# A change to a kernel

A Trainium2 kernel in raw Bass for eight cores. Each change is traced through the code before it is run; then its result is given, and at the end why.

## The inputs

From the reference program:

~~~python
D_MODEL = 1024
BATCH = 8
SEQ = 4096
DEPTH = 1
N_META = 16
SWA_HEADS = 8
SWA_KV_HEADS = 2
SWA_HEAD_DIM = 64
SWA_WIDTH = SWA_HEADS * SWA_HEAD_DIM
SWA_KV_WIDTH = SWA_KV_HEADS * SWA_HEAD_DIM
WINDOW = 128
GLA_HEADS = 4
GLA_WIDTH = D_MODEL - SWA_WIDTH
GLA_V_DIM = GLA_WIDTH // GLA_HEADS
GLA_K_DIM = GLA_V_DIM // 2
GLA_K_WIDTH = GLA_HEADS * GLA_K_DIM
GLA_GATE_RANK = 16
GLA_TAU = 16.0
GLA_CHUNK = 64
D_FF = ((8 * D_MODEL + 3 * 256 - 1) // (3 * 256)) * 256
LN_EPS = 1e-5
RMS_EPS = 1e-6
ALPHA = (2.0 * DEPTH) ** 0.25
BETA = (8.0 * DEPTH) ** -0.25
IN_SPLITS = (SWA_WIDTH, SWA_KV_WIDTH, SWA_KV_WIDTH,
             GLA_K_WIDTH, GLA_K_WIDTH, GLA_WIDTH,
             GLA_WIDTH, GLA_GATE_RANK)
D_IN = int(sum(IN_SPLITS))
NEG_INF = -1e30
def setup_inputs(seed: int = 0) -> dict:
    key = jax.random.key(seed)
    ks = jax.random.split(key, 20)
    f32 = jnp.float32
    nrm = lambda k, shape, s: jax.random.normal(k, shape, dtype=f32) * s
    col_scale = np.ones((D_IN,), dtype=np.float32)
    off = np.concatenate([[0], np.cumsum(IN_SPLITS)])
    col_scale[off[2]:off[3]] = BETA
    col_scale[off[5]:off[6]] = BETA
    return {
        "x": nrm(ks[0], (BATCH, SEQ, D_MODEL), 1.0),
        "meta_tokens": nrm(ks[1], (N_META, D_MODEL), 1.0),
        "ln_in_g": 1.0 + nrm(ks[2], (D_MODEL,), 0.02),
        "ln_in_b": nrm(ks[3], (D_MODEL,), 0.02),
        "w_in": nrm(ks[4], (DEPTH, D_MODEL, D_IN), D_MODEL ** -0.5) * jnp.asarray(col_scale),
        "b_in": nrm(ks[5], (DEPTH, D_IN), 0.02),
        "w_gate_lr2": nrm(ks[6], (DEPTH, GLA_GATE_RANK, GLA_K_WIDTH), GLA_GATE_RANK ** -0.5),
        "b_gate_lr2": nrm(ks[7], (DEPTH, GLA_K_WIDTH), 0.1),
        "attn_sinks": nrm(ks[8], (DEPTH, SWA_HEADS), 0.5),
        "gla_norm_g": 1.0 + nrm(ks[9], (DEPTH, GLA_V_DIM), 0.02),
        "w_out": nrm(ks[10], (DEPTH, D_MODEL, D_MODEL), BETA * D_MODEL ** -0.5),
        "ln1_g": 1.0 + nrm(ks[11], (DEPTH, D_MODEL), 0.02),
        "ln1_b": nrm(ks[12], (DEPTH, D_MODEL), 0.02),
        "w_ffn_gate": nrm(ks[13], (DEPTH, D_MODEL, D_FF), D_MODEL ** -0.5),
        "w_ffn_up": nrm(ks[14], (DEPTH, D_MODEL, D_FF), D_MODEL ** -0.5),
        "w_ffn_down": nrm(ks[15], (DEPTH, D_FF, D_MODEL), BETA * D_FF ** -0.5),
        "ln2_g": 1.0 + nrm(ks[16], (DEPTH, D_MODEL), 0.02),
        "ln2_b": nrm(ks[17], (DEPTH, D_MODEL), 0.02),
    }
~~~

## The kernel

This version passes the check below. Parts that the changes do not touch are left out, as marked.

~~~python
import numpy as np
from contextlib import ExitStack
import ml_dtypes
import concourse.bass as bass
import concourse.mybir as mybir
from concourse.bass_utils import run_bass_kernel_spmd
F32 = mybir.dt.float32
BF16 = mybir.dt.bfloat16
AF = mybir.ActivationFunctionType
ALU = mybir.AluOpType
D = 1024
NM = 16
DFF = 2816
NFC = DFF // 128
ALPHA = 2.0 ** 0.25
LN_EPS = 1e-5
RMS_EPS = 1e-6
TB = 512
LN8 = float(np.log(0.125))
NS = 5
NWI, NWD = 9, 11
C_TRI, C_Q, C_K, C_QG, C_KG, C_GLR, C_GN, C_SINK, C_NH, C_EPS = 0, 128, 136, 138, 140, 142, 143, 144, 152, 156
NC32 = 160
B_ID, B_CUR, B_PREV, B_ONE, B_ONEM = 0, 128, 256, 384, 448
NC16 = 512
V_GLA, V_SWA, V_R = 0, 512, 640
def host_consts():
    bf = ml_dtypes.bfloat16
    j = np.arange(128)[:, None]
    i = np.arange(128)[None, :]
    c = {}
    c16 = np.zeros((128, NC16), np.float32)
# ... lines 33 to 43 left out
    for h in range(8):
        qrows[0, h, :] = slopes[h]
        qrows[1, h, :] = -slopes[h] * np.tile(a, TB // 128)
# ... lines 47 to 50 left out
    kb[0, :, :] = np.tile(a, 5)[None, :]
    kb[2, :, :] = (np.arange(640) // 128)[None, :]
    c["kbrows"] = kb.astype(bf)
    km = np.ones((4, 2, 32, 16), np.float32)
    km[0] = (np.arange(16) - 16.0)[None, None, :]
    km[2] = (1.0 - 4.0 * (np.arange(32) // 4))[None, :, None]
    c["kmrows"] = km.astype(bf)
    return c
def front_steps(b):
    s = [(("k", b, 0), 1.8), (("vs", b, 0), 2.0), (("gl", b, 0), 1.8), (("q", b, 0), 1.8), (("q", b, 1), 1.8)]
    s += [(("lg", b, 0), 1.0), (("lg", b, 1), 1.0), (("sp", b, 0), 0.0), (("q", b, 2), 1.8), (("q", b, 3), 1.8)]
    s += [(("cu", b, 0), 1.0), (("cu", b, 1), 1.0)]
    s += [(("qg", b, 0), 1.8), (("qg", b, 1), 1.8), (("kg", b, 0), 1.8), (("kg", b, 1), 1.8)]
    s += [(("vg", b, 0), 3.6), (("vg", b, 1), 3.6), (("rg", b, 0), 3.6), (("rg", b, 1), 3.6)]
    return s
def tile_steps(b, j):
    half = ("half", 0, 0)
    s = [("sc", b, 2 * j), half, half, ("mk", b, 2 * j), ("kt", b, j), ("am", b, j), half]
    s += [("ot", b, j - 1)] if j > 0 else []
    s += [half, ("pv", b, 2 * j), half]
    s += [("op", b, j - 1), ("n1", b, j - 1)] if j > 0 else []
    s += [("sc", b, 2 * j + 1), half, ("mk", b, 2 * j + 1), ("o", b, j), half]
    s += [("m1", b, j - 1)] if j > 0 else []
    s += [half, ("og", b, j), ("pv", b, 2 * j + 1), half]
    return s
def end_steps(b, nblk, dn):
    nxt = b + 1 < nblk
    d = [[dn[n]] if dn else [] for n in range(22)]
    n0 = lambda kind, j: [(kind, b + 1, j)] if nxt else []
    s = [("c1", b, 0), ("c1", b, 1), ("ot", b, 3)] + d[0] + d[1] + [("op", b, 3), ("n1", b, 3)] + d[2]
    s += d[3] + [("t1", b, 0)] + d[4] + [("m1", b, 3), ("c1", b, 2)] + d[5] + [("t1", b, 1)] + n0("ln", 0) + d[6] + d[7]
    s += [("c1", b, 3), ("t1", b, 2)] + n0("m0", 0) + d[8] + n0("c0", 0) + d[9] + d[10] + [("t1", b, 3)] + n0("t0", 0) + d[11] + n0("ln", 1)
    s += d[12] + n0("m0", 1) + d[13] + n0("c0", 1) + n0("ln", 2) + d[14] + n0("t0", 1)
    s += d[15] + n0("m0", 2) + n0("ln", 3) + d[16] + n0("c0", 2) + d[17] + n0("m0", 3) + d[18] + n0("t0", 2)
    s += d[19] + n0("c0", 3) + d[20] + d[21] + n0("t0", 3)
    return s
def first_order(nblk):
    casts = [("cf", 0, i) for i in range(NFC + NWD)]
    e = lambda *kinds: [(k[:2], 0, int(k[2:])) for k in kinds]
    n0 = lambda kind, j: [(kind, 1, j)] if nblk > 1 else []
    order = [("set", 0, 0)] + e("ln0", "ln1", "m00", "c00", "ln2", "m01", "t00", "c01", "ln3", "m02", "t01", "c02", "ml0", "m03",
                                "t02", "lo0", "c03", "t03")
    steps = [("xl", 1, j) for j in range(4)] if nblk > 1 else []
    steps += [step for step, _ in front_steps(0)][:12]
    steps += e("sc0", "qg0", "mk0", "sc1", "qg1", "mk1", "pv0", "sc2", "kg0", "mk2", "pv1", "sc3", "kg1", "mk3", "pv2", "sc4", "vg0")
    steps += e("mk4", "pv3", "sc5", "vg1", "mk5", "pv4") + n0("ln", 0) + e("sc6", "rg0", "mk6", "pv5") + n0("m0", 0)
    steps += e("sc7", "kt0", "am0", "rg1", "mk7", "pv6") + [("o", 0, 0)]
    steps += e("kt1", "am1", "og0", "pv7", "ot0") + [("o", 0, 1)] + e("kt2", "am2", "og1", "op0", "n10", "ot1") + [("o", 0, 2)]
    steps += e("kt3", "am3", "og2", "m10", "op1", "c10", "n11", "ot2") + [("o", 0, 3)] + e("og3", "m11", "op2", "t10", "c11", "n12")
    steps += e("ot3", "m12", "op3", "t11", "c12", "n13", "t12", "m13", "c13", "t13")
    for n, step in enumerate(steps):
        order.append(step)
        if n >= 20 and n % 4 == 0:
            order += casts[:1]
            casts = casts[1:]
    return order, casts
def spread(order, casts):
    out, n, need = [], 0, {("gu", i): ("cf", 0, i) for i in range(NFC)}
    need.update({("wd", i): ("cf", 0, NFC + i) for i in range(NWD)})
    for step in order:
        kind, b, i = step
        if kind in ("gg", "gp", "dn"):
            c = need[CHUNK[kind](i)]
            while c in casts:
                out.append(casts.pop(0))
        out.append(step)
        n += 1 if n or kind == "gg" else 0
        if casts and n and n % 4 == 0:
            out.append(casts.pop(0))
    return out
def step_order(nblk):
    order, casts = first_order(nblk)
    for b in range(nblk):
        if b == 1:
            order = spread(order, casts)
        halves = [(kind, b, f) for f in range(NFC) for kind in ("gg", "gp")]
        dn = [("dn", b, i) for i in range(22)]
        norms = [(kind, b - 1, j) for j in range(4) for kind in ("n2", "m2")] if b > 0 else []
        if b + 1 == nblk:
            for n, step in enumerate(halves + dn):
                order += [step] + (norms[:1] if n % 3 == 2 else [])
                norms = norms[1:] if n % 3 == 2 else norms
            for j in range(4):
                order += [("dt", b, j)] + [(kind, b, j) for kind in ("n2", "m2")]
            continue
        early = 6
        if b == 0:
            for j in range(4):
                order += [("ln", 1, j)] if j > 0 else []
                order += [halves.pop(0)]
                order += ([("m0", 1, j)] if j > 0 else []) + [("c0", 1, j), halves.pop(0), ("t0", 1, j)]
            early = 0
        else:
            order += [halves.pop(0), halves.pop(0)]
        front = front_steps(b + 1)
        total, at, most = sum(w for _, w in front), 0.0, early
        for n, (step, w) in enumerate(front):
            order.append(step)
            at += w
            order += norms[:1]
            norms = norms[1:]
            while early > max(0.0, most - most * at / total):
                order.append(halves.pop(0))
                early -= 1
        order += [("xl", b + 2, j) for j in range(4)] if b + 2 < nblk else []
        for j in range(4):
            for step in tile_steps(b + 1, j):
                order.append(halves.pop(0) if step[0] == "half" else step)
        order += halves + end_steps(b + 1, nblk, dn)
    return order if nblk > 1 else spread(order, casts)
CHUNK = {"k": lambda i: ("wi", 0), "vs": lambda i: ("wi", 0), "q": lambda i: ("wi", 1 + i // 2), "qg": lambda i: ("wi", 3),
         "kg": lambda i: ("wi", 4), "vg": lambda i: ("wi", 5 + i), "rg": lambda i: ("wi", 7 + i), "gg": lambda i: ("gu", i),
         "gp": lambda i: ("gu", i),
         "dn": lambda i: ("wd", i // 2)}
NBANK = {"lo": 1, "k": 1, "vs": 1, "gl": 1, "lg": 1, "cu": 1, "q": 1, "qg": 1, "kg": 1, "vg": 2, "rg": 2, "kt": 1, "am": 1,
         "o": 2, "ot": 1, "op": 2, "t0": 1, "t1": 1, "sc": 3, "pv": 1}
NBANK_META = {"k": 1, "vs": 1, "gl": 1, "lg": 1, "cu": 1, "kg": 2, "vg": 1, "rg": 1}
def weight_plan(order):
    number, chunks, last = {}, [], []
    for step in order:
        kind, b, i = step
        if kind in CHUNK:
            key = (b,) + CHUNK[kind](i)
            if key[0] == 0 and key[1] == "wi" and key[2] >= 5:
                continue
            if key not in number:
                number[key] = len(chunks)
                chunks.append(key)
                last.append(step)
            last[number[key]] = step
    return number, chunks, last
def bank_plan(order):
    banks, n = {}, 0
    for step in order:
        kind, b, i = step
        k = NBANK.get(kind, 0)
        if kind in NBANK_META and b == 0 and (kind not in ("lg", "cu", "kg") or i == 1) and (kind != "rg" or i == 0):
            k += NBANK_META[kind]
        banks[step] = [(n + m) % 4 for m in range(k)]
        n += k
    return banks
def numbered(order, kinds):
    return {step: n for n, step in enumerate(s for s in order if s[0] in kinds)}
class Waits:
    def __init__(self, engine):
        self.engine, self.met = engine, {}
    def wait_ge(self, s, v):
        if v > self.met.get(s.name, 0):
            self.engine.wait_ge(s, v)
            self.met[s.name] = v
def build(nblk):
    S = nblk * TB
    nc = bass.Bass("TRN2", target_bir_lowering=False, dynamic_dma_scratch_size=4096)
    di = lambda n, s, d=F32: nc.dram_tensor(n, s, d, kind="ExternalInput").ap()
    x = di("x", [S, D])
    meta = di("meta_tokens", [NM, D])
    lnv = di("lnv", [6, D])
    w_in = di("w_in", [NWI, 128, 2048])
    w_glr = di("w_glr", [128, 128])
    c32 = di("c32", [128, NC32])
# ... lines 211 to 219 left out
    out = nc.dram_tensor("out", [S, D], F32, kind="ExternalOutput").ap()
    wi_s = nc.dram_tensor("wi_s", [NWI, 128, 2048], BF16).ap()
    gu_s = nc.dram_tensor("gu_s", [NFC, 128, 2048], BF16).ap()
    wd_s = nc.dram_tensor("wd_s", [NWD, 128, 2048], BF16).ap()
    order = step_order(nblk)
    wnum, wchunks, wlast = weight_plan(order)
    banks = bank_plan(order)
    lnn = numbered(order, ("ml", "ln", "n1", "n2"))
    htn = numbered(order, ("c0", "c1"))
    for step, n in numbered(order, ("t0", "t1")).items():
        assert htn[("c" + step[0][1],) + step[1:]] == n
    wslot = lambda step: wnum[(step[1],) + CHUNK[step[0]](step[2])]
    tok = lambda b, j: 4 * (b % 3) + j
    with ExitStack() as es:
        sb = lambda n, s, d: es.enter_context(nc.sbuf_tensor(n, s, d))
        WS = [sb(f"WS{i}", [128, 2048], BF16) for i in range(NS)]
        W_OUT = sb("W_OUT", [128, 8, D], BF16)
        WGL = sb("WGL", [128, 8, 16], BF16)
        LNC = sb("LNC", [128, 6, D], F32)
        BTOK = sb("BTOK", [128, 1152], F32)
# ... lines 240 to 242 left out
        TOK = [sb(f"TOK{i}", [128, D], F32) for i in range(12)]
        HB = [sb(f"HB{i}", [128, D], BF16) for i in range(2)]
        HT0 = sb("HT0", [128, 8, TB], BF16)
        HMT = sb("HMT", [128, 8, 16], BF16)
        HT1 = sb("HT1", [128, 8, TB], BF16)
        QST = sb("QST", [128, 8, TB], BF16)
        KST = sb("KST", [128, 2, 640], BF16)
        VS = sb("VS", [128, 5, 2, 65], BF16)
        KMT = sb("KMT", [128, 2, 32, 16], BF16)
        VM = sb("VM", [128, 2, 65], BF16)
        PT = [sb(f"PT{i}", [128, 2, TB], BF16) for i in range(2)]
        PTM = sb("PTM", [128, 2, TB], BF16)
        RDEN = sb("RDEN", [128, 2, 4], F32)
        AT = sb("AT", [128, NFC, TB], BF16)
        SGF = [sb(f"SGF{i}", [128, TB], F32) for i in range(2)]
        GLR = sb("GLR", [32, TB], F32)
        GLRM = sb("GLRM", [32, 16], F32)
        GE = sb("GE", [128, 4, 256], F32)
        G32 = sb("G32", [128, 4, TB], F32)
        EBL = sb("EBL", [128, 2, 2, 4], F32)
        QTZ = sb("QTZ", [128, 4, TB], BF16)
        KTT = sb("KTT", [128, 2, TB], BF16)
        VG = sb("VG", [128, 4, TB], BF16)
        KH = sb("KH", [128, 2, 128], BF16)
        AM = sb("AM", [128, 4, 128], BF16)
        U = sb("U", [128, 2, 128], F32)
        SBF = sb("SBF", [128, 2, 128], BF16)
        OGB = sb("OGB", [128, TB], BF16)
        OSB = sb("OSB", [128, 4, TB], BF16)
        OT = [sb(f"OT{i}", [128, 8, 128], BF16) for i in range(2)]
        SQJ = sb("SQJ", [128, TB], BF16)
        SS = sb("SS", [128, 2, 4], F32)
        LNS = [sb(f"LNS{i}", [128, 16], F32) for i in range(4)]
        PB = [es.enter_context(nc.psum_tensor(f"PB{i}", [128, 512], F32)) for i in range(8)]
        PH = [p[:].bitcast(BF16) for p in PB]
        EB1 = G32[:, 0:2, :]
        EB2 = G32[:, 2:4, :]
        TH = [GE[:, 2 * i:2 * i + 2, :] for i in range(2)]
        WX = [AT[:, 4 * i:4 * i + 4, :].rearrange("p a b -> p (a b)") for i in range(4)]
        WOF = TOK[8:12]
        HM = HT1[:].rearrange("p a b -> p (a b)").bitcast(F32)
        XM = HM[0:16, 0:1024]
        GEM = HM[0:16, 1024:1280]
        EB2M = HM[:, 1280:1312].rearrange("p (k t) -> p k t", k=2)
        KTM = HM[:, 1312:1328].bitcast(BF16).rearrange("p (k t) -> p k t", k=2)
        KHM = HM[0:16, 1328:1456].bitcast(BF16)
        VGM = HM[0:16, 1456:1712].bitcast(BF16)
        IDB = C16[:, B_ID:B_ID + 128]
        TRI = C32[:, C_TRI:C_TRI + 128]
        MCUR = C16[:, B_CUR:B_CUR + 128]
        MPREV = C16[:, B_PREV:B_PREV + 128]
        bias = lambda c, rows=slice(0, 128): C32[rows, c:c + 1]
        sem = lambda n: es.enter_context(nc.semaphore(n))
# ... lines 296 to 300 left out
        m_cast = [sem(f"m_cast{i}") for i in range(6)]
        m_wc = [sem(f"m_wc{i}") for i in range(NWI)]
        m_wb = [sem(f"m_wb{i}") for i in range(NWI)]
        m_meta = sem("m_meta")
        (p_meta, p_ht, p_k, p_vs, p_gl, p_lg, p_cu, p_q, p_qg, p_kg, p_vg, p_rg, p_kt, p_a, p_o, p_u, p_ot, p_op,
         p_sc, p_pv, p_gu, p_dn, p_dt) = (sem(n) for n in (
            "p_meta", "p_ht", "p_k", "p_vs", "p_gl", "p_lg", "p_cu", "p_q", "p_qg", "p_kg", "p_vg", "p_rg", "p_kt", "p_a",
            "p_o", "p_u", "p_ot", "p_op", "p_sc", "p_pv", "p_gu", "p_dn", "p_dt"))
        (a_set, a_meta, a_hb, a_ht, a_kp, a_k, a_glr, a_ge, a_sp, a_cu, a_q, a_tg, a_kh, a_sq, a_ot, a_pt, a_ptm, a_sg) = (
            sem(n) for n in ("a_set", "a_meta", "a_hb", "a_ht", "a_kp", "a_k", "a_glr", "a_ge", "a_sp", "a_cu", "a_q", "a_tg", "a_kh",
                             "a_sq", "a_ot", "a_pt", "a_ptm", "a_sg"))
        (d_set, d_meta, d_ls, d_lv, d_lt, d_lo, d_vp, d_vs, d_qg, d_kg, d_vg, d_r, d_rg, d_am, d_u, d_sbf, d_og, d_rd, d_ost,
         d_h1, d_sg, d_at, d_hr, d_pt) = (sem(n) for n in (
# ... lines 314 to 316 left out
        NDSET = 8
# ... lines 318 to 320 left out
        def _(sp):
            on = Waits(sp)
            def load_weights(n):
                b, name, i = wchunks[n]
                if n >= NS:
                    kind, lb, li = wlast[n - NS]
                    if n < 2 * NS:
                        on.wait_ge(m_wb[n - NS], 16)
                    if kind in ("vs", "kg") and lb == 0:
                        on.wait_ge(p_meta, {"vs": 3, "kg": 8}[kind])
                    elif kind == "vs":
                        on.wait_ge(p_vs, lb + 1)
                    elif kind == "q":
# ... lines 334 to 340 left out
                    elif kind == "rg":
                        on.wait_ge(p_rg, 4 * lb + 2 * li + 2)
                    elif kind == "gp":
                        on.wait_ge(p_gu, 2 * (lb * NFC + li) + 2)
                    elif kind == "dn":
                        on.wait_ge(p_dn, lb * 22 + li + 1)
# ... lines 347 to 354 left out
            for step in order:
                kind, b, i = step
                if kind == "set":
                    sp.dma_start(out=XM, in_=meta).then_inc(m_meta, 16)
                    sp.dma_start(out=C32[:], in_=c32).then_inc(m_c32, 16)
                    sp.dma_start(out=C16[:], in_=c16).then_inc(m_c16, 16)
                    sp.dma_start(out=LNC[:, 0, :], in_=lnv[0].partition_broadcast(128)).then_inc(m_ln0, 16)
                    sp.dma_start(out=LNC[:, 1, :], in_=lnv[1].partition_broadcast(128)).then_inc(m_ln0, 16)
                    for j in range(4):
                        sp.dma_start(out=TOK[j][:], in_=x[j * 128:(j + 1) * 128, :]).then_inc(m_x[j], 16)
                    sp.dma_start(out=WG2[:], in_=wg2).then_inc(m_wg2, 16)
                    sp.dma_start(out=BTOK[:], in_=btok.partition_broadcast(128)).then_inc(m_btok, 16)
                    on.wait_ge(g_set, 3)
                    sp.dma_start(out=QST[64:68, :, :], in_=qrows).then_inc(m_aug, 16)
                    sp.dma_start(out=KST[64:68, :, :], in_=kbrows).then_inc(m_aug, 16)
                    sp.dma_start(out=KMT[64:68, :, :, :], in_=kmrows).then_inc(m_aug, 16)
                elif kind == "xl":
                    s = tok(b, i)
                    if b == 1:
                        on.wait_ge(m_wc[NWI - 1], 16)
                    if b >= 3:
                        on.wait_ge(m_out[s], 16 * (b // 3))
                    if b == 2:
                        on.wait_ge(a_set, 7)
                    t = 4 * b + i
                    sp.dma_start(out=TOK[s][:], in_=x[t * 128:(t + 1) * 128, :]).then_inc(m_x[s], 16)
                elif kind in CHUNK and b == 0 and CHUNK[kind](i) == ("wi", kept):
                    c = kept
                    on.wait_ge(m_wc[c], 16)
                    sp.dma_start(out=wi_s[c], in_=WS[c][:] if c < NS else WX[c - NS]).then_inc(m_wb[c], 16)
                    kept += 1
                    if kept == NWI:
                        for k in range(4, 6):
                            sp.dma_start(out=LNC[:, k, :], in_=lnv[k].partition_broadcast(128)).then_inc(m_ln2, 16)
                elif kind in CHUNK and (b,) + CHUNK[kind](i) in wnum and wslot(step) == loaded:
                    load_weights(loaded)
                    loaded += 1
            for s in range(12):
                on.wait_ge(m_out[s], 16 * ((nblk - 1 - s // 4) // 3 + 1))
        @block.gpsimd
        def _(pool):
            on = Waits(pool)
            def cast(c, o, a):
                if c >= 6:
                    on.wait_ge(m_cast[c % 6], 16 * (c // 6))
                pool.dma_start(out=o, in_=a).then_inc(m_cast[c % 6], 16)
            def cast_in(c):
                pool.dma_start(out=WS[c][:] if c < NS else WX[c - NS], in_=w_in[c]).then_inc(m_wc[c], 16)
            for step in order:
                kind, b, i = step
                T = 4 * b + i
                if kind == "set":
                    pool.memset(QST[64:128, :, :], 0.0).then_inc(g_set, 1)
                    pool.memset(KST[64:128, :, :], 0.0).then_inc(g_set, 1)
                    pool.memset(KMT[64:128, :, :, :], 0.0).then_inc(g_set, 1)
                    on.wait_ge(g_set, 3)
                    on.wait_ge(m_x[1], 16)
                    cast_in(0)
                    pool.dma_start(out=WGL[:].rearrange("p k n -> p (k n)"), in_=w_glr).then_inc(m_wgl, 16)
                elif kind == "pv" and b == 0:
                    on.wait_ge(p_pv, i + 1)
                elif kind == "cf":
                    if i < NFC:
                        cast(i, gu_s[i], w_gu[i])
                    else:
                        cast(i, wd_s[i - NFC], w_fd[i - NFC])
                elif kind in ("ml", "ln", "n1", "n2"):
                    n = lnn[step]
                    L = LNS[n % 4][0:16] if kind == "ml" else LNS[n % 4]
                    on.wait_ge(m_c32, 16)
                    on.wait_ge(d_lv, n + 1)
                    pool.tensor_tensor(out=L[:, 14:15], in0=L[:, 14:15], in1=C32[0:L.shape[0], C_NH:C_NH + 1],
                                       op=ALU.pow).then_inc(g_rs, 1)
                    if kind == "ln" and b == 0:
                        cast_in(2 * i + 1)
                        cast_in(2 * i + 2)
                        if i == 3:
# ... lines 432 to 444 left out
        def _(pe):
            on = Waits(pe)
            freed = {}
            def bank(k, s, v):
                if k in freed:
                    on.wait_ge(*freed[k])
                freed[k] = (s, v)
                return PB[k]
            def weights(step):
                kind, b, i = step
                if (b,) + CHUNK[kind](i) not in wnum:
                    c = CHUNK[kind](i)[1]
                    on.wait_ge(m_wc[c], 16)
                    return WX[c - NS]
                n = wslot(step)
                if n < NS:
                    on.wait_ge(m_wc[n], 16)
                    return WS[n]
                on.wait_ge(m_ws[n % NS], 16 * (n // NS))
                return WS[n % NS]
            def mm_group(o, pairs):
                n = len(pairs)
                for idx, (l, r) in enumerate(pairs):
                    ins = pe.matmul(o, lhsT=l, rhs=r, start=(idx == 0), stop=(idx == n - 1))
                return ins
            for step in order:
                kind, b, i = step
                T = 4 * b + i
                tc = slice(i * 128, (i + 1) * 128)
                bk = banks[step]
                if kind in ("k", "vs", "q", "qg", "kg", "vg", "rg", "gl"):
                    on.wait_ge(a_ht, htn[("c0", b, 3)] + 1)
                if kind == "lo":
                    on.wait_ge(m_c16, 16)
                    on.wait_ge(a_meta, 1)
                    bank(bk[0], a_meta, 2)
                    for kk in range(8):
                        ins = pe.transpose(out=PH[bk[0]][:, kk * 16:(kk + 1) * 16], in_=HB[1][0:16, kk * 128:(kk + 1) * 128],
                                           identity=IDB[0:16, 0:16])
                    ins.then_inc(p_meta, 1)
                elif kind in ("t0", "t1"):
                    n = htn[("c" + kind[1], b, i)]
                    on.wait_ge(m_c16, 16)
                    on.wait_ge(a_hb, n + 1)
                    bank(bk[0], a_ht, n + 1)
                    for kk in range(8):
                        ins = pe.transpose(out=PH[bk[0]][:, kk * 128:(kk + 1) * 128], in_=HB[n % 2][:, kk * 128:(kk + 1) * 128],
                                           identity=IDB)
                    ins.then_inc(p_ht, 1)
                elif kind == "k":
                    W = weights(step)
# ... lines 496 to 501 left out
                elif kind == "vs":
                    W = weights(step)
# ... lines 504 to 519 left out
                elif kind == "lg":
# ... lines 521 to 528 left out
                    if b == 0 and i == 1:
                        on.wait_ge(a_meta, 5)
                        o = bank(bk[1], a_meta, 6)
                        pe.matmul(o[0:16, 0:256], lhsT=GLRM[:, :], rhs=WG2[:, :], start=True, stop=True).then_inc(p_meta, 1)
                elif kind == "cu":
                    on.wait_ge(m_c32, 16)
# ... lines 535 to 547 left out
                elif kind == "q":
                    W = weights(step)
# ... lines 550 to 552 left out
                elif kind in ("qg", "kg"):
                    W = weights(step)
# ... lines 555 to 568 left out
                elif kind in ("vg", "rg"):
                    W = weights(step)
                    for m in range(2):
# ... lines 572 to 577 left out
                        ins.then_inc(p_vg if kind == "vg" else p_rg, 1)
                    if b == 0 and kind == "vg":
                        o = bank(bk[2], d_meta, 3 + i)
                        mm_group(o[0:16, 0:256], [(HMT[:, kk, :], W[:, kk * 256:(kk + 1) * 256]) for kk in range(8)]).then_inc(p_meta, 1)
                    elif b == 0 and i == 0:
                        on.wait_ge(a_meta, 10)
                        on.wait_ge(d_meta, 4)
                        o = bank(bk[2], d_meta, 5)
                        for h in range(4):
                            p, r = h // 2, 64 * (h % 2)
                            ins = pe.matmul(o[r:r + 64, p * 128:(p + 1) * 128], lhsT=KHM[:, p * 128 + r:p * 128 + r + 64],
                                            rhs=VGM[:, h * 128:(h + 1) * 128], start=True, stop=True)
                        ins.then_inc(p_meta, 1)
                elif kind == "kt":
                    on.wait_ge(d_kg, 2 * b + 2)
                    bank(bk[0], a_kh, T + 1)
                    for p in range(2):
                        ins = pe.transpose(out=PH[bk[0]][:, p * 128:(p + 1) * 128], in_=KTT[:, p, tc], identity=IDB)
                    ins.then_inc(p_kt, 1)
                elif kind == "am":
                    on.wait_ge(d_qg, 2 * b + 2)
                    o = bank(bk[0], d_am, T + 1)
                    for p in range(2):
                        ins = pe.matmul(o[:, p * 256:(p + 1) * 256], lhsT=KTT[:, p, tc], rhs=QTZ[:, 2 * p:2 * p + 2, tc],
                                        start=True, stop=True)
                    ins.then_inc(p_a, 1)
                elif kind == "o":
# ... lines 605 to 608 left out
                    for h in range(4):
                        pe.matmul(o[:, h * 128:(h + 1) * 128], lhsT=AM[:, h, :], rhs=VG[:, i, h * 128:(h + 1) * 128],
                                  start=True, stop=False)
                        ins = pe.matmul(o[:, h * 128:(h + 1) * 128], lhsT=QTZ[:, h, tc], rhs=SBF[:, h // 2, :],
                                        start=False, stop=True)
                    ins.then_inc(p_o, 1)
                    on.wait_ge(a_kh, T + 1)
                    o = bank(bk[1], d_u, T + 1)
                    for h in range(4):
                        p, r = h // 2, 64 * (h % 2)
                        ins = pe.matmul(o[r:r + 64, p * 128:(p + 1) * 128], lhsT=KH[:, p, r:r + 64],
                                        rhs=VG[:, i, h * 128:(h + 1) * 128], start=True, stop=True)
                    ins.then_inc(p_u, 1)
                elif kind == "ot":
                    on.wait_ge(d_ost, 2 * T + 2)
                    on.wait_ge(d_og, T + 1)
                    bank(bk[0], a_ot, T + 1)
                    for h in range(4):
                        pe.transpose(out=PH[bk[0]][:, h * 128:(h + 1) * 128], in_=OSB[:, i, h * 128:(h + 1) * 128], identity=IDB)
                    for h in range(4):
                        ins = pe.transpose(out=PH[bk[0]][:, 512 + h * 128:640 + h * 128], in_=OGB[:, h * 128:(h + 1) * 128],
                                           identity=IDB)
                    ins.then_inc(p_ot, 1)
                elif kind == "op":
                    on.wait_ge(m_wout, 16)
                    on.wait_ge(a_set, 7)
                    on.wait_ge(a_ot, T + 1)
                    for hf in range(2):
                        o = bank(bk[hf], d_h1, 2 * T + hf + 1)
                        mm_group(o[:, :], [(OT[i % 2][:, kk, :], W_OUT[:, kk, hf * 512:(hf + 1) * 512])
                                           for kk in range(8)]).then_inc(p_op, 1)
                elif kind == "sc":
                    n, j, k = 8 * b + i, i // 2, i % 2
                    t = 4 * b + j
                    qv = QST[:, 4 * k:4 * k + 4, j * 128:(j + 1) * 128]
                    n0 = 2 * n - min(n, 2)
                    on.wait_ge(m_aug, 48)
                    on.wait_ge(a_q, 8 * b + 8)
                    on.wait_ge(a_k, 2 * b + 2)
                    on.wait_ge(a_meta, 4)
                    o = bank(bk[0], a_pt, n0 + 1)
                    pe.matmul(o[:, :], lhsT=KST[:, k, 128 + 128 * j:256 + 128 * j], rhs=qv, start=True,
                              stop=True).then_inc(p_sc, 1)
                    if t > 0:
                        o = bank(bk[1], a_pt, n0 + 2)
                        pe.matmul(o[:, :], lhsT=KST[:, k, 128 * j:128 + 128 * j], rhs=qv, start=True,
                                  stop=True).then_inc(p_sc, 1)
                    o = bank(bk[2], a_ptm, n + 1)
                    pe.matmul(o[0:16, :], lhsT=KMT[:, k, t, :], rhs=qv, start=True, stop=True).then_inc(p_sc, 1)
                elif kind == "pv":
                    n, j, k = 8 * b + i, i // 2, i % 2
                    t = 4 * b + j
                    n0 = 2 * n - min(n, 2)
                    on.wait_ge(d_pt, n + 1)
                    on.wait_ge(a_ptm, n + 1)
                    on.wait_ge(d_vs, b + 1)
                    on.wait_ge(d_meta, 1)
                    on.wait_ge(d_set, NDSET)
                    pb = bank(bk[0], d_ost, n + 1)
                    for g in range(4):
                        o, gc = pb[:, g * 65:(g + 1) * 65], slice(g * 128, (g + 1) * 128)
                        pe.matmul(o, lhsT=PT[k][:, 0, gc], rhs=VS[:, j + 1, k, :], start=True, stop=False)
                        if t > 0:
                            pe.matmul(o, lhsT=PT[k][:, 1, gc], rhs=VS[:, j, k, :], start=False, stop=False)
                        ins = pe.matmul(o, lhsT=PTM[:, k, gc], rhs=VM[:, k, :], start=False, stop=True)
                    ins.then_inc(p_pv, 1)
                elif kind == "gg":
                    n = b * NFC + i
                    W = weights(step)
                    on.wait_ge(a_ht, htn[("c1", b, 3)] + 1)
                    o = bank(4 + 2 * (i % 2), d_sg, n + 1)
                    mm_group(o[:, :], [(W[:, kk * 128:(kk + 1) * 128], HT1[:, kk, :]) for kk in range(8)]).then_inc(p_gu, 1)
                elif kind == "gp":
                    n = b * NFC + i
                    W = weights(step)
                    o = bank(5 + 2 * (i % 2), d_at, n + 1)
                    mm_group(o[:, :], [(W[:, 1024 + kk * 128:1024 + (kk + 1) * 128], HT1[:, kk, :]) for kk in range(8)]).then_inc(p_gu, 1)
                elif kind == "dn":
                    n, hf, s = b * 22 + i, i // 11, i % 11
                    if b + 1 == nblk and i >= 12:
                        continue
                    W = weights(step)
                    own = 0 if b + 1 == nblk and hf == 1 else 4
                    on.wait_ge(d_at, b * NFC + 2 * s + 2)
                    for j in range(4):
                        for sub in range(2):
                            fc = 2 * s + sub
                            w0 = (i % 2) * 1024 + sub * 512
                            if fc == 0:
                                bank(own + j, d_hr, 8 * b + 4 * hf + j + 1)
                            ins = pe.matmul(PB[own + j][:, :], lhsT=AT[:, fc, j * 128:(j + 1) * 128], rhs=W[:, w0:w0 + 512],
                                            start=(fc == 0), stop=(fc == NFC - 1))
                    ins.then_inc(p_dn, 1)
                elif kind == "dt":
                    for m in range(12, 22):
                        W = weights(("dn", b, m))
                        for sub in range(2):
                            fc = 2 * (m - 11) + sub
                            w0 = (m % 2) * 1024 + sub * 512
                            ins = pe.matmul(PB[i][:, :], lhsT=AT[:, fc, tc], rhs=W[:, w0:w0 + 512], start=False, stop=(fc == NFC - 1))
                    ins.then_inc(p_dt, 1)
        @block.scalar
        def _(act):
            on = Waits(act)
            for step in order:
                kind, b, i = step
                T = 4 * b + i
                bk = banks[step]
                if kind == "lo":
                    on.wait_ge(d_lo, lnn[("ml", 0, 0)] + 1)
# ... lines 719 to 725 left out
                    act.activation(out=C32[32:33, C_SINK:C_SINK + 8], in_=C32[32:33, C_SINK:C_SINK + 8], func=AF.Exp).then_inc(a_set, 1)
                elif kind in ("c0", "c1"):
                    n = htn[step]
                    on.wait_ge(d_lo, lnn[("ln" if kind == "c0" else "n1", b, i)] + 1)
                    on.wait_ge(p_ht, n - 1)
                    if n >= 3:
                        on.wait_ge(p_meta, 1)
                    act.activation(out=HB[n % 2][:], in_=TOK[tok(b, i)][:], func=AF.Copy).then_inc(a_hb, 1)
                elif kind in ("t0", "t1"):
                    n = htn[("c" + kind[1], b, i)]
                    dst = HT0 if kind == "t0" else HT1
# ... lines 737 to 739 left out
                elif kind == "k":
                    on.wait_ge(p_k, b + 1)
                    if b > 0:
                        on.wait_ge(a_k, 2 * b)
                        act.activation(out=KST[0:64, :, 0:128], in_=KST[0:64, :, 512:640], func=AF.Copy).then_inc(a_kp, 1)
                        on.wait_ge(a_kp, b)
                    for k in range(2):
# ... lines 747 to 841 left out
                elif kind == "sc":
                    n, k = 8 * b + i, i % 2
                    t = 4 * b + i // 2
                    ns = 3 * n - min(n, 2)
                    on.wait_ge(p_sc, ns + 1)
                    on.wait_ge(p_pv, n - 1)
                    act.activation(out=PT[k][:, 0, :], in_=PB[bk[0]][:, :], func=AF.Exp).then_inc(a_pt, 1)
                    if t > 0:
                        on.wait_ge(p_sc, ns + 2)
                        act.activation(out=PT[k][:, 1, :], in_=PB[bk[1]][:, :], func=AF.Exp).then_inc(a_pt, 1)
                    on.wait_ge(p_sc, ns + (3 if t > 0 else 2))
                    on.wait_ge(d_set, NDSET)
                    act.activation(out=PTM[0:16, k, :], in_=PB[bk[2]][0:16, :], func=AF.Exp).then_inc(a_ptm, 1)
                elif kind == "gg":
                    n = b * NFC + i
                    on.wait_ge(p_gu, 2 * n + 1)
                    on.wait_ge(d_at, n - 1)
                    act.activation(out=SGF[i % 2][:], in_=PB[4 if i % 2 == 0 else 6][:, :], func=AF.Tanh, scale=0.5).then_inc(a_sg, 1)
        @block.vector
        def _(dve):
            on = Waits(dve)
            def norm_first(n, t, L, gain):
                P = t.shape[0]
                on.wait_ge(d_lo, n - 3)
                dve.bn_stats(out=L[:, 0:6], in_=t[:, 0:512])
                dve.bn_stats(out=L[:, 6:12], in_=t[:, 512:1024]).then_inc(d_ls, 1)
                on.wait_ge(d_ls, 2 * n + 1)
                dve.bn_aggr(out=L[:, 12:14], in_=L[:, 0:12]).then_inc(d_ls, 1)
                on.wait_ge(d_ls, 2 * n + 2)
                dve.tensor_scalar(out=L[:, 14:15], in0=L[:, 13:14], scalar1=LN_EPS, scalar2=None, op0=ALU.add).then_inc(d_lv, 1)
                dve.scalar_tensor_tensor(out=t, in0=t, scalar=L[:, 12:13], in1=LNC[0:P, gain, :], op0=ALU.subtract,
                                         op1=ALU.mult).then_inc(d_lt, 1)
            def norm_last(n, t, L, gain):
                P = t.shape[0]
                on.wait_ge(g_rs, n + 1)
                on.wait_ge(d_lt, n + 1)
                dve.scalar_tensor_tensor(out=t, in0=t, scalar=L[:, 14:15], in1=LNC[0:P, gain + 1, :], op0=ALU.mult,
                                         op1=ALU.add).then_inc(d_lo, 1)
            for step in order:
                kind, b, i = step
                T = 4 * b + i
# ... lines 883 to 1030 left out
                elif kind == "mk":
                    n = 8 * b + i
                    nt = 1 if n < 2 else 2
                    on.wait_ge(m_c16, 16)
                    on.wait_ge(a_pt, 2 * n - min(n, 2) + nt)
                    v = PT[n % 2][:, 0:nt, :].rearrange("p t (g q) -> p t g q", g=4)
                    dve.tensor_tensor(out=v, in0=v, in1=C16[:, B_CUR:B_CUR + 128 * nt].rearrange("p (t q) -> p t q", t=nt).unsqueeze(2)
# ... lines 1038 to 1061 left out
                elif kind == "gp":
                    n = b * NFC + i
                    on.wait_ge(p_gu, 2 * n + 2)
                    on.wait_ge(d_sg, n + 1)
                    for c in range(NS, NWI):
# ... lines 1067 to 1074 left out
                elif kind == "dn" and i % 11 == 10 and not (b + 1 == nblk and i == 21):
# ... lines 1076 to 1078 left out
                    for j in range(4):
                        t = TOK[tok(b, j)]
                        on.wait_ge(d_lo, lnn[("n1", b, j)] + 1)
                        dve.scalar_tensor_tensor(out=t[:, cs], in0=t[:, cs], scalar=ALPHA, in1=PB[4 + j][:, :],
                                                 op0=ALU.mult, op1=ALU.add).then_inc(d_hr, 1)
# ... lines 1084 to 1120 left out
def kernel(**inputs):
    Bn, S, _ = np.asarray(inputs["x"]).shape
    nc = build(S // TB)
    in_maps = [lay_out(inputs, bi) for bi in range(Bn)]
    res = run_bass_kernel_spmd(nc, in_maps, core_ids=list(range(Bn)))
    return np.stack([np.asarray(r["out"], dtype=np.float32) for r in res.results], axis=0)
~~~

## The check

Each version is built for the chip and then run in the instruction-level simulator with its race detector on. The run must end, and the outputs must be finite and agree with the reference within bounds. A version can fail by a data race, a semaphore race, a deadlock, NaN or inf, wrong values, a read of memory that it has not written, or a refusal by the build. The simulator fills memory that was never written with NaN and refuses most reads of bytes that still belong to an earlier tile.

## Change 1, to the kernel above

~~~diff
--- before.py
+++ after.py
@@ -77,7 +77,7 @@
     nxt = b + 1 < nblk
     d = [[dn[n]] if dn else [] for n in range(22)]
     n0 = lambda kind, j: [(kind, b + 1, j)] if nxt else []
-    s = [("c1", b, 0), ("c1", b, 1), ("ot", b, 3)] + d[0] + d[1] + [("op", b, 3), ("n1", b, 3)] + d[2]
+    s = [("c1", b, 0), ("c1", b, 1)] + d[0] + [("ot", b, 3)] + d[1] + [("op", b, 3), ("n1", b, 3)] + d[2]
     s += d[3] + [("t1", b, 0)] + d[4] + [("m1", b, 3), ("c1", b, 2)] + d[5] + [("t1", b, 1)] + n0("ln", 0) + d[6] + d[7]
     s += [("c1", b, 3), ("t1", b, 2)] + n0("m0", 0) + d[8] + n0("c0", 0) + d[9] + d[10] + [("t1", b, 3)] + n0("t0", 0) + d[11] + n0("ln", 1)
     s += d[12] + n0("m0", 1) + d[13] + n0("c0", 1) + n0("ln", 2) + d[14] + n0("t0", 1)
@@ -90,14 +90,16 @@
     n0 = lambda kind, j: [(kind, 1, j)] if nblk > 1 else []
     order = [("set", 0, 0)] + e("ln0", "ln1", "m00", "c00", "ln2", "m01", "t00", "c01", "ln3", "m02", "t01", "c02", "ml0", "m03",
                                 "t02", "lo0", "c03", "t03")
-    steps = [("xl", 1, j) for j in range(4)] if nblk > 1 else []
-    steps += [step for step, _ in front_steps(0)][:12]
-    steps += e("sc0", "qg0", "mk0", "sc1", "qg1", "mk1", "pv0", "sc2", "kg0", "mk2", "pv1", "sc3", "kg1", "mk3", "pv2", "sc4", "vg0")
-    steps += e("mk4", "pv3", "sc5", "vg1", "mk5", "pv4") + n0("ln", 0) + e("sc6", "rg0", "mk6", "pv5") + n0("m0", 0)
-    steps += e("sc7", "kt0", "am0", "rg1", "mk7", "pv6") + [("o", 0, 0)]
-    steps += e("kt1", "am1", "og0", "pv7", "ot0") + [("o", 0, 1)] + e("kt2", "am2", "og1", "op0", "n10", "ot1") + [("o", 0, 2)]
-    steps += e("kt3", "am3", "og2", "m10", "op1", "c10", "n11", "ot2") + [("o", 0, 3)] + e("og3", "m11", "op2", "t10", "c11", "n12")
-    steps += e("ot3", "m12", "op3", "t11", "c12", "n13", "t12", "m13", "c13", "t13")
+    steps = [("xl", 1, j) for j in range(4)]
+    steps += [step for step, _ in front_steps(0)][:5] + n0("ln", 0) + [step for step, _ in front_steps(0)][5:10] + n0("ln", 1) + n0("m0", 0)
+    steps += [step for step, _ in front_steps(0)][10:12]
+    steps += e("sc0", "qg0", "mk0") + n0("m0", 1) + e("sc1", "qg1", "mk1", "pv0") + n0("ln", 2) + e("sc2", "kg0", "mk2", "pv1") + n0("m0", 2)
+    steps += e("sc3", "kg1", "mk3", "pv2") + n0("ln", 3) + e("sc4", "vg0", "mk4", "pv3") + n0("m0", 3)
+    steps += n0("c0", 0) + e("sc5", "vg1", "mk5", "pv4") + n0("c0", 1) + e("sc6", "rg0", "mk6", "pv5", "sc7", "kt0", "am0", "rg1", "mk7", "pv6")
+    steps += [("o", 0, 0)] + n0("t0", 0) + e("kt1", "am1", "og0", "pv7") + n0("t0", 1) + n0("c0", 2) + n0("c0", 3) + e("ot0") + [("o", 0, 1)] + n0("t0", 2)
+    steps += e("kt2", "am2", "og1", "op0", "n10") + n0("t0", 3) + e("ot1") + [("o", 0, 2)] + [("k", 1, 0)]
+    steps += e("kt3", "am3", "og2", "m10", "op1", "c10", "n11", "ot2") + [("o", 0, 3)] + [("vs", 1, 0), ("q", 1, 0)] + e("og3", "m11", "op2", "t10", "c11", "n12")
+    steps += e("ot3", "m12") + [("q", 1, 1), ("q", 1, 2)] + e("op3", "t11", "c12", "n13", "t12") + [("q", 1, 3)] + e("m13", "c13", "t13")
     for n, step in enumerate(steps):
         order.append(step)
         if n >= 20 and n % 4 == 0:
@@ -135,14 +137,14 @@
             continue
         early = 6
         if b == 0:
-            for j in range(4):
-                order += [("ln", 1, j)] if j > 0 else []
-                order += [halves.pop(0)]
-                order += ([("m0", 1, j)] if j > 0 else []) + [("c0", 1, j), halves.pop(0), ("t0", 1, j)]
+            for j in range(8):
+                order.append(halves.pop(0))
             early = 0
         else:
             order += [halves.pop(0), halves.pop(0)]
         front = front_steps(b + 1)
+        if b == 0:
+            front = [f for f in front if f[0][0] not in ("k", "vs", "q")]
         total, at, most = sum(w for _, w in front), 0.0, early
         for n, (step, w) in enumerate(front):
             order.append(step)
@@ -184,6 +186,9 @@
     for step in order:
         kind, b, i = step
         k = NBANK.get(kind, 0)
+        if b == 0 and kind in ("sc", "pv", "op"):
+            banks[step] = {"sc": [4, 5, 6], "pv": [7], "op": [4 + 2 * (i % 2), 5 + 2 * (i % 2)]}[kind]
+            continue
         if kind in NBANK_META and b == 0 and (kind not in ("lg", "cu", "kg") or i == 1) and (kind != "rg" or i == 0):
             k += NBANK_META[kind]
         banks[step] = [(n + m) % 4 for m in range(k)]
@@ -371,7 +376,7 @@
                 elif kind == "xl":
                     s = tok(b, i)
                     if b == 1:
-                        on.wait_ge(m_wc[NWI - 1], 16)
+                        on.wait_ge(m_wc[4], 16)
                     if b >= 3:
                         on.wait_ge(m_out[s], 16 * (b // 3))
                     if b == 2:
@@ -413,6 +418,8 @@
                     pool.dma_start(out=WGL[:].rearrange("p k n -> p (k n)"), in_=w_glr).then_inc(m_wgl, 16)
                 elif kind == "pv" and b == 0:
                     on.wait_ge(p_pv, i + 1)
+                elif kind == "gp" and b == 0:
+                    on.wait_ge(p_gu, 2 * i + 2)
                 elif kind == "cf":
                     if i < NFC:
                         cast(i, gu_s[i], w_gu[i])
@@ -646,15 +653,13 @@
                     on.wait_ge(a_q, 8 * b + 8)
                     on.wait_ge(a_k, 2 * b + 2)
                     on.wait_ge(a_meta, 4)
-                    o = bank(bk[0], a_pt, n0 + 1)
-                    pe.matmul(o[:, :], lhsT=KST[:, k, 128 + 128 * j:256 + 128 * j], rhs=qv, start=True,
-                              stop=True).then_inc(p_sc, 1)
+                    own = bank(bk[0], a_pt, n0 + 1)
+                    prev = bank(bk[1], a_pt, n0 + 2) if t > 0 else None
+                    met = bank(bk[2], a_ptm, n + 1)
+                    pe.matmul(own[:, :], lhsT=KST[:, k, 128 + 128 * j:256 + 128 * j], rhs=qv, start=True, stop=True).then_inc(p_sc, 1)
                     if t > 0:
-                        o = bank(bk[1], a_pt, n0 + 2)
-                        pe.matmul(o[:, :], lhsT=KST[:, k, 128 * j:128 + 128 * j], rhs=qv, start=True,
-                                  stop=True).then_inc(p_sc, 1)
-                    o = bank(bk[2], a_ptm, n + 1)
-                    pe.matmul(o[0:16, :], lhsT=KMT[:, k, t, :], rhs=qv, start=True, stop=True).then_inc(p_sc, 1)
+                        pe.matmul(prev[:, :], lhsT=KST[:, k, 128 * j:128 + 128 * j], rhs=qv, start=True, stop=True).then_inc(p_sc, 1)
+                    pe.matmul(met[0:16, :], lhsT=KMT[:, k, t, :], rhs=qv, start=True, stop=True).then_inc(p_sc, 1)
                 elif kind == "pv":
                     n, j, k = 8 * b + i, i // 2, i % 2
                     t = 4 * b + j
~~~

### Trace

1. The hunks in order.
 - `end_steps`: `("ot", b, 3)` moves behind `d[0]`.
 - `first_order`: `xl`, `k`, `vs` and `q` of block 1 become unconditional. The `ln`, `m0`, `c0`, `t0` steps of block 1 move in among block 0's attention. This touches LNS, HB, HT0, KST, VS, QST and banks 0 to 3.
 - `step_order`: block 0 issues eight halves without the norm steps, and `k`, `vs`, `q` leave block 1's front.
 - `bank_plan`: block 0's `sc`, `pv`, `op` take banks 4 to 7 and no longer advance `n`.
 - SP `xl`: the wait becomes `m_wc[4]`.
 - Pool: `gp` of block 0 waits `p_gu`.
 - PE `sc`: three `bank` calls come before the matmuls.

2. `end_steps`. `dn` uses banks 4 to 7 there and `ot` uses banks 0 to 3, except in the last block, which does not call `end_steps`. PE keeps `ot` before `op`. The move closes.

3. Does the unconditional `xl` or `k` of block 1 break a one-block build? `kernel` builds `S // TB`, which for SEQ = 4096 is 8, so block 1 exists. Closed for these inputs.

4. Norm numbering. `lnn` gives `ln` 0 to 3 the numbers 0 to 3, `ml` 4, `ln(1,j)` 5 to 8 and `n1(0,0)` 9. `ln(1,1)`, number 6, has `on.wait_ge(d_lo, n - 3)`, so `d_lo` 3, long met. `ln(1,2)` follows `m0(1,1)`. The `norm_last` calls stay in number order, so `d_lo`, `d_lt` and `g_rs` remain counts in order. Closed.

5. HB and the assert. The cast order is `c0(1,0..3)` as 4 to 7, then `c1(0,0)` as 8. The transpose order is `t0(1,0..3)`, then `t1(0,0)`, so the assert holds. `c0(1,2)`, number 6, waits `p_ht` 5, which is `t0(1,0)`, listed earlier. `c0(1,3)` waits 6, which is `t0(1,1)`, also earlier. `c1(0,1)`, number 9, waits 8, which is `t0(1,3)`, earlier. Closed.

6. HT0 is read last by block 0 in `rg1`, which precedes `t0(1,0)` on PE. The ACT wait that guards the write lies in left-out lines. KST and QST: ACT has already waited for every `p_sc` of `sc7` before it reaches `k(1,0)`, so its writes follow those reads.

7. Weights. Block 1's `wi` 0, 1, 2 become numbers 5, 6, 7 in slots 0, 1, 2. `load_weights` waits `m_wb[n - NS]`, which for these three is also the store of the very chunk being read back. `gu` 0 and 1 become 8 and 9 in slots 3 and 4. PE reads with `m_ws[n % NS]` at 16. Closed as far as the lines are printed.

8. SP and Pool. `xl(1,j)` fills TOK 4 to 7, while `WOF` is TOK 8 to 11, so weakening the wait to `m_wc[4]` exposes no staged bytes. Pool's new wait `p_gu >= 2*i + 2` stands at `gp` i in the list, and `first_order` puts `cf` i ahead of `gg` i. No cycle there.

9. The `sc` hunk. Block 0 has distinct banks 4, 5, 6, and later blocks have three consecutive ring banks of four. The earlier holders are all released by earlier steps. `op0` takes 4 and 5, `op1` 6 and 7, and `freed` carries the ACT or DVE release. `gg` 0 finds bank 4 freed by `d_h1`. Closed.

10. The ring of banks 0 to 3, run by hand around `o`. `NBANK` gives `o` 2, `kt` 1, `am` 1, `t0` 1, `k` 1. Before the change the list reads `o0, kt1, am1, og0, pv7`. With `o0` on a and a+1, `kt1` has a+2, `am1` a+3, and `pv7` returns to a only after `og0`. Four banks fit exactly.
 After the change the list is `[("o", 0, 0)] + n0("t0", 0) + e("kt1", "am1", "og0", "pv7")`. Now `o0` has a and a+1, `t0(1,0)` a+2, `kt1` a+3, and `am1` gets (a+4) % 4 = a, the bank holding the output of `o0`.

11. When is bank a released? In the printed part of `o`, the output matmuls end with `p_o`, and the second bank is `bank(bk[1], d_u, T + 1)`. The release pair for `bk[0]` is in left-out lines 605 to 608. The printed evidence is that `ot` waits `d_og` T + 1 before it transposes `OGB`, and `og` is a separate step after `am1`. The only storage declared for the gated output is `OGB`; no fp32 buffer for a copy of the PSUM output is visible. So the output most likely stays in bank a until the DVE work of `og0`.

12. The cycle. PE at `am1` calls `bank(bk[0], d_am, T + 1)`, which first waits for what `freed[a]` holds, apparently `d_og` reaching 1. DVE walks the same `order`, and `am1` stands before `og0`. `d_am` is a DVE semaphore, and the mask product needs `p_a` at 2, which PE raises only after `am1`'s matmuls. Then DVE waits for `p_a`, PE waits for `d_og`, and `og0` sits behind DVE's wait. The Trainium skill describes the VectorE queue as strict FIFO, so `og0` cannot overtake.

13. Could the other insertions avoid it? `o1, t0(1,2), kt2, am2, og1` and `o2, k(1,0), kt3, am3, og2` each span five ring banks too. Moving `pv`, `sc` and `op` to banks 4 to 7 does not help, since none of them lay between `o` and `am`. The start value of a does not matter, as five consecutive banks modulo four always meet.

14. Weighing. The data hazards of the moved steps close on printed waits or list order. The ring overrun at `am1` would hold on every schedule, in block 0, before any output is stored. One unseen link is the release of `o`'s first bank. If that release is an earlier semaphore than `og`'s, the version would likely pass. The forecast is a hang between PE at `am1` and DVE ahead of `og0`.

Verdict before the run: it deadlocks (chance of passing: 22 in 100).

### Result

The version deadlocked.

~~~text
DeadlockException: Deadlock detected!
simulate(): machine quiescent with 5 timeline(s) still parked — deadlock:
  Core 0: PE waits for DVE, DVE waits for PE.
  Core 0: PE is stuck at I-1911 (EventSemaphore, just before kernel.py:608): d_og (Sem222) is 0 and must be >= 1. DVE I-14301 (TensorScalarPtr, kernel.py:1033) would add 1, but comes 7 instructions after I-14294, where DVE is stuck; 31 more instructions would add to it.
  Core 0: DVE is stuck at I-14294 (EventSemaphore, just before kernel.py:1009): p_a (Sem178) is 1 and must be >= 2. PE I-1913 (Matmult, kernel.py:608) would add 1, but comes 2 instructions after I-1911, where PE is stuck; 30 more instructions would add to it.
  Core 0: PL is stuck at I-902 (EventSemaphore, just before kernel.py:405): p_pv (Sem184) is 7 and must be >= 8. PE I-1928 (Matmult, kernel.py:678) would add 1, but comes 17 instructions after I-1911, where PE is stuck; 56 more instructions would add to it.
  Core 0: ACT is stuck at I-12185 (EventSemaphore, just before kernel.py:743): p_ht (Sem166) is 5 and must be >= 6. PE I-1938 (Matmult, kernel.py:498) would add 1, but comes 27 instructions after I-1911, where PE is stuck; 58 more instructions would add to it.
  Core 0: SP is stuck at I-102 (EventSemaphore, just before kernel.py:358): p_vs (Sem168) is 1 and must be >= 2. PE I-2122 (Matmult, kernel.py:475) would add 1, but comes 211 instructions after I-1911, where PE is stuck; 6 more instructions would add to it.
~~~

## Trying a fix

Steps 10 to 12 found it. The PE wait at `kernel.py:608` for `d_og` 1 is `am1` reusing the first bank of `o0`; the DVE wait for `p_a` 2 is ahead of `og0`. A repair can leave four ring banks from `o` to `og`, for all three inserted steps.

~~~diff
--- before.py
+++ after.py
@@ -97,7 +97,7 @@
     steps += e("sc3", "kg1", "mk3", "pv2") + n0("ln", 3) + e("sc4", "vg0", "mk4", "pv3") + n0("m0", 3)
     steps += n0("c0", 0) + e("sc5", "vg1", "mk5", "pv4") + n0("c0", 1) + e("sc6", "rg0", "mk6", "pv5", "sc7", "kt0", "am0", "rg1", "mk7", "pv6")
-    steps += [("o", 0, 0)] + n0("t0", 0) + e("kt1", "am1", "og0", "pv7") + n0("t0", 1) + n0("c0", 2) + n0("c0", 3) + e("ot0") + [("o", 0, 1)] + n0("t0", 2)
-    steps += e("kt2", "am2", "og1", "op0", "n10") + n0("t0", 3) + e("ot1") + [("o", 0, 2)] + [("k", 1, 0)]
-    steps += e("kt3", "am3", "og2", "m10", "op1", "c10", "n11", "ot2") + [("o", 0, 3)] + [("vs", 1, 0), ("q", 1, 0)] + e("og3", "m11", "op2", "t10", "c11", "n12")
+    steps += [("o", 0, 0)] + e("kt1", "am1", "og0") + n0("t0", 0) + e("pv7") + n0("t0", 1) + n0("c0", 2) + n0("c0", 3) + e("ot0") + [("o", 0, 1)]
+    steps += e("kt2", "am2", "og1") + n0("t0", 2) + e("op0", "n10") + n0("t0", 3) + e("ot1") + [("o", 0, 2)]
+    steps += e("kt3", "am3", "og2") + [("k", 1, 0)] + e("m10", "op1", "c10", "n11", "ot2") + [("o", 0, 3)] + [("vs", 1, 0), ("q", 1, 0)] + e("og3", "m11", "op2", "t10", "c11", "n12")
     steps += e("ot3", "m12") + [("q", 1, 1), ("q", 1, 2)] + e("op3", "t11", "c12", "n13", "t12") + [("q", 1, 3)] + e("m13", "c13", "t13")
     for n, step in enumerate(steps):
~~~

Each `o`, `kt`, `am` run now takes exactly four ring banks before its `og`, and `o3`, `vs`, `q` also take four. The transposes keep their order, `c0(1,2)` and `c10` still find their `p_ht` counts in earlier steps, and `k(1,0)` still follows `t0(1,3)`. The risk is what the hang hid: left-out guards on HT0, KST, VS and QST, and the fixed banks of `op`. Passing is more likely than not. Chance of passing: 69 in 100.

The patched version passed the check.

The run confirms that the order with the three moves ends, without a race and with outputs in bounds; the patched version was not run on a chip. It cures the fault. It keeps `t0(1,0)`, `t0(1,2)` and `k(1,0)` in block 0's part of the list and only moves each behind the `og` that releases the bank. The moves at `am2` and `am3` were not tested alone. The unconditional block 1 `xl`, `k`, `vs` and `q` would still need `nblk > 1` in a one-block build.

## Why change 1 failed

The rule comes from the printed code: `bank_plan` hands out ring banks modulo four, and `bank` makes PE wait for the previous holder's release, so a release that stands in a later step of the shared order than the bank's next use is safe only where the releasing engine can reach it without waiting for the PE work that is held up. Before the change `o0`, `kt1` and `am1` used exactly four banks before `og0`.

A chip would hang too (not run): the Trainium skill's TensorE page keeps matmuls in program order and its VectorE queue is strict FIFO, and its hang page lists unsatisfiable semaphore waits.

The trace in hindsight. Steps 10 to 12 decided it and hold. Step 11 inferred the release of `o`'s first bank, which stands in left-out lines; the message settles that it is `d_og`. Step 13 named the same overrun at `am2` and `am3`. No run reached either in the changed order; the patched version moves the inserted step behind `og` at all three places. Steps 6 and 7 left the ACT guard on HT0 and part of `load_weights` unseen. The patched version passed with the race detector on, so what those lines hold suffices for its order. Step 14's statement that the moved steps' hazards close on printed waits or list order overstates what those two steps showed.

To carry over. When steps are interleaved into an order whose PSUM banks come from a rotating counter, recount the banks taken between a step and the step that releases its bank. If the count exceeds the ring, check whether the releasing engine must first wait for the blocked step.
